# A change to a kernel

A Trainium2 kernel in raw Bass. Each change is traced through the code before it is run; then its result is given, and at the end why.

## The inputs

From the reference program:

~~~python
D_MODEL = 1024
BATCH = 1
SEQ = 512
DEPTH = 2
N_EVEN = (DEPTH + 1) // 2
N_ODD = DEPTH // 2
MLA_HEADS = 8
MLA_Q_RANK = 384
MLA_KV_RANK = 256
MLA_NOPE = 64
MLA_ROPE = 32
MLA_V = 64
MLA_QK = MLA_NOPE + MLA_ROPE
Q_BLOCK = 128
RET_HEADS = 8
RET_DK = 64
RET_DV = 64
RET_CHUNK = 128
RET_DECAY_BASE = 5.0
GLA_HEADS = 4
GLA_DK = 128
GLA_DV = 256
GLA_GATE_RANK = 16
GLA_TAU = 16.0
GLA_CHUNK = 64
D_FF = 2816
CONV_W = 3
ROPE_THETA = 10000.0
EPS = 1e-6
EVEN_SPLIT = (MLA_Q_RANK, MLA_KV_RANK, MLA_ROPE,
              RET_HEADS * RET_DK, RET_HEADS * RET_DK, RET_HEADS * RET_DV, RET_HEADS * RET_DV)
EVEN_IN = MLA_Q_RANK + MLA_KV_RANK + MLA_ROPE + 2 * RET_HEADS * RET_DK + 2 * RET_HEADS * RET_DV
EVEN_OUT = MLA_HEADS * MLA_V + RET_HEADS * RET_DV
ODD_SPLIT = (GLA_HEADS * GLA_DK, GLA_HEADS * GLA_DK, GLA_HEADS * GLA_DV, GLA_HEADS * GLA_DV,
             GLA_GATE_RANK, GLA_GATE_RANK)
ODD_OUT = GLA_HEADS * GLA_DV
D_MIX = D_MODEL
FOX_HEADS = 8
N_GROUPS = 4
def setup_inputs(seed=0):
    out = dict(first_inputs(seed))
    for name, value in second_inputs(seed + 1).items():
        if name != "x":
            out[name + "_2"] = value
    return out
def setup_inputs(seed=0):
    import zlib
    import numpy as np
    out = dict(_drawn_inputs(seed))
    spreads = {}
    factors = {'mla_q_norm': 8.0,
     'mla_kv_norm': 8.0,
     'mla_q_head_norm': 8.0,
     'mla_k_head_norm': 8.0,
     'ret_out_norm': 13.175,
     'gla_b_gate_fwd': 2.996,
     'gla_b_gate_bwd': 3.142,
     'gla_out_norm': 12.255,
     'ffn_conv_b': 2.75,
     's5_a_re_2': 64.0,
     's5_a_im_2': 31.928,
     's5_log_dt_2': 36.304,
     's5_b_re_2': 45.888,
     's5_b_im_2': 49.872,
     's5_c_re_2': 48.296,
     's5_c_im_2': 51.496,
     's5_b_glu_2': 200.0,
     'mlstm_conv_b_2': 48.455,
     'mlstm_i_bias_2': 64.0,
     'moe_b_group_2': 27.109,
     'moe_b_expert_2': 27.149,
     'ffn_norm': 4.205}
    for name, (base, spread) in spreads.items():
        noise = np.random.default_rng([zlib.crc32(name.encode()), seed]).standard_normal(out[name].shape)
        drawn = base * np.exp(spread * noise) if base else spread * noise
        out[name] = jnp.asarray(drawn.astype(out[name].dtype))
    for name, factor in factors.items():
        out[name] = (out[name] * factor).astype(out[name].dtype)
    return out
~~~

## The kernel

This version passes the check below. Parts that the changes do not touch are left out, as marked.

~~~python
from contextlib import ExitStack
import numpy as np
import concourse.bass as bass
from concourse import mybir
ALU = mybir.AluOpType
ACT = mybir.ActivationFunctionType
F32 = mybir.dt.float32
F16 = mybir.dt.float16
U32 = mybir.dt.uint32
I32 = mybir.dt.int32
AX = mybir.AxisListType.X
MUL, ADD, SUB, MAX, MIN = ALU.mult, ALU.add, ALU.subtract, ALU.max, ALU.min
S = 512
D = 1024
# ... lines 15 to 66 left out
class Sig:
    def __init__(self, sem):
        self.sem, self.n, self.at = sem, 0, {}
    def up(self, *event):
        self.n += 1
        self.at[event] = self.n
        return self.sem, 1
    def dma(self, *event):
        self.n += 16
        self.at[event] = self.n
        return self.sem, 16
    def mark(self, *event):
        self.at[event] = self.n
    def past(self, *event):
        return self.sem, self.at[event]
    def now(self):
        return self.sem, self.n
class Count(Sig):
    def past(self, *event):
        return self.sem, 0
# ... lines 87 to 94 left out
    def wait_ge(self, sem, value):
        if self.seen.get(id(sem), 0) < value:
            self.seen[id(sem)] = value
            self.e.wait_ge(sem, value)
# ... lines 99 to 106 left out
class Kernel:
    def __init__(self, nc, ins, out, ctx):
        self.nc, self.ins, self.out, self.ctx = nc, ins, out, ctx
        self.sems, self.sigs, self.kind = {}, {}, Count
        self.X = self.sb("X", [128, KT, S])
        self.T = self.sb("T", [128, NT, S])
        self.AS = self.sb("AS", [128, 2 * KT, S], F16)
        self.raw = self.sb("raw", [128, 2, SLOT])
        self.WS = self.sb("WS", [128, 2, 2, SLOT], F16)
        self.junk = self.sb("junk", [128, 1024], F16)
        self.cols = self.sb("cols", [128, NCOL])
        self.csts = self.sb("csts", [128, NCST])
        self.small = self.sb("small", [128, 320])
        self.sc = self.sb("sc", [128, 96])
        self.wf = self.sb("wf", [128, 64])
        self.PB = [ctx.enter_context(nc.psum_tensor(f"PB{i}", [128, S], F32)) for i in range(8)]
        self.x = [self.X[:, i, :] for i in range(KT)]
        self.h = [self.T[:, 42 + i, :] for i in range(KT)]
        self.wide = self.AS[:, :, :].rearrange("p a b -> p (a b)").bitcast(F32)
        self.wide8 = self.wide.rearrange("p (t s) -> p t s", t=8)
        self.as_hi = [self.AS[:, i, :] for i in range(KT)]
# ... lines 128 to 134 stand in the diff
        if name not in self.sigs:
            if name not in self.sems:
                self.sems[name] = self.ctx.enter_context(self.nc.semaphore(name))
            self.sigs[name] = self.kind(self.sems[name])
        return self.sigs[name]
    def write(self):
        self.kind = Sig
        old, self.sigs = self.sigs, {}
        for name, sig in old.items():
            self.s(name).at.update(sig.at)
# ... lines 145 to 171 left out
    def normed_parts(self, stage, which):
        return Parts(self.as_hi, self.as_lo, self.sc[:, 72 + which:73 + which], self.s(f"dve_{stage}"), "norm",
# ... lines 174 to 177 left out
def sp_load(k, e, w, i):
# ... lines 179 to 184 left out
    e.dma_start(out, k.ins[name][t0:t1].rearrange("t p k c -> p t (k c)")).then_inc(*k.s(f"raw{i % 2}").dma(i))
# ... lines 186 to 195 left out
def pool_sum(k, e, w, i):
# ... lines 197 to 200 left out
    e.partition_all_reduce(ar, st, 128, bass.bass_isa.ReduceOp.add).then_inc(*k.s("pool_split").up("sum", i))
def scale_of(e, w, sig, total, log2n, s, inv, tmp, *event):
    ti, si = tmp.bitcast(I32), s.bitcast(I32)
    e.tensor_scalar(ti, total.bitcast(I32), 23, None, ALU.logical_shift_right).then_inc(*sig.up("exponent", *event))
# ... lines 205 to 319 left out
def act_square_sum(k, e, w, i, a, *event):
    w.wait_ge(*k.s("act_junk").now())
    e.activation(k.junk[:, 0:S], a, ACT.Square, accum_out=k.small[:, 256 + i:257 + i]).then_inc(*k.s("act_junk").up(*event))
# ... lines 323 to 335 left out
    which = NORM_GAIN[stage]
# ... lines 337 to 343 left out
    which = NORM_GAIN[stage]
# ... lines 345 to 356 left out
def pool_total(k, e, w, stage, tag):
    v, g = k.s(f"dve_{stage}"), k.s(f"pool_{stage}")
    w.wait_ge(*v.past("sum", tag))
    e.partition_all_reduce(k.small[:, 289:290], k.small[:, 288:289], 128, bass.bass_isa.ReduceOp.add).then_inc(
# ... lines 361 to 378 left out
def pe_out(k, e, w, stage, name, act, then, free, tile=pe_tile, warm=0):
# ... lines 380 to 442 left out
def setup_sp(k, e, w):
    ones = CST["ones"][0]
    e.dma_start(k.cols[:, :], k.ins["cols"]).then_inc(*k.s("in_cols").dma("cols"))
    e.dma_start(k.cst("ones"), k.ins["csts"][:, ones:ones + 128]).then_inc(*k.s("in_ones").dma("ones"))
    for j in range(2):
        e.dma_start(k.X[:, 4 * j:4 * j + 4, :], k.ins["xT"][512 * j:512 * j + 512, :].rearrange("(t p) s -> p t s", p=128)).then_inc(
            *k.s(f"x_half{j}").dma("x"))
    for q in range(4):
        e.dma_start(k.quarters(0)[1][q], k.ins[CHUNKS[0][0]][q].rearrange("p k c -> p (k c)")).then_inc(*k.s(f"first{q}").dma("w"))
    e.dma_start(k.csts[:, 0:ones], k.ins["csts"][:, 0:ones]).then_inc(*k.s("in_csts").dma("left"))
    e.dma_start(k.csts[:, ones + 128:], k.ins["csts"][:, ones + 128:]).then_inc(*k.s("in_csts").dma("both"))
# ... lines 454 to 483 left out
def even0_tiles(k):
    class At:
# ... lines 486 to 506 left out
        rows = [k.flat(22 + 2 * j, 24 + 2 * j, 768) for j in range(4)]
# ... lines 508 to 523 left out
    PB = k.PB
# ... lines 525 to 716 left out
    PB, H = k.PB, k.h
# ... lines 718 to 910 left out
    PB, H = k.PB, k.h
# ... lines 912 to 961 left out
    e.tensor_copy(m.tmp[5], m.tmp[4].bitcast(I32)).then_inc(*v.up("pos"))
# ... lines 963 to 1135 left out
    e.iota(m.ri, [[1, 896]], base=-384, channel_multiplier=-1).then_inc(*g.up("iota"))
# ... lines 1137 to 1147 left out
        stage, before = f"ffn{layer}", ("even0", "odd0")[layer]
        up, down = f"w_up{layer}", f"w_down{layer}"
# ... lines 1150 to 1168 left out
def s5_pe(k, e, w, t):
# ... lines 1170 to 1182 left out
    if t == S5_KERN:
        w.wait_ge(*v.past("s5_out", 3))
        w.wait_ge(*a.past("s5_turn", 0))
        for c in range(4):
            for z in range(2):
                for q in range(4):
                    st = 32 * (4 * c + q)
                    out = k.PB[4][32 * q:32 * q + 32, 128 * c:128 * c + 128].rearrange("p (j o) -> p j o", j=4)
                    x = e.matmul(out, z5.bb[z][:, st:st + 32], z5.out4[z][:, :, st:st + 32], start=z == 0, stop=z == 1,
                                 skip_group_check=True)
# ... lines 1193 to 1208 left out
def s5_products(k, e, w, t):
    z5 = s5_at(k)
    a, v, p = k.s("act_ffn1"), k.s("dve_ffn1"), k.s("pe_ffn1")
    def drive(s):
        lr, li = (x.unsqueeze(2).to_broadcast([128, 16, 32]) for x in z5.lam[3 - s])
        d0, d1, b0, b1, spare = (by_pair(x) for x in (*z5.drive, *z5.bb, z5.spare))
# ... lines 1215 to 1241 left out
    if t == S5_B:
        zr, zi = (x.unsqueeze(2).to_broadcast([128, 16, 32]) for x in (z5.zr, z5.zi))
        b0, b1, br, bi, spare = (by_pair(x) for x in (*z5.bb, z5.br, z5.bi, z5.spare))
# ... lines 1245 to 1517 left out
def odd0_at(k):
    class At:
# ... lines 1520 to 1528 left out
        at = [k.t(31), k.t(32)]
# ... lines 1530 to 1551 left out
    return k.PB[b[0 if q in (1, 2) else 1]][:, 256 * (q // 2):256 * (q // 2) + 256]
# ... lines 1553 to 1571 left out
def odd0_pe(k, e, w):
    m, p, a, v, g = odd0_at(k), k.s("pe_odd0"), k.s("act_odd0"), k.s("dve_odd0"), k.s("pool_odd0")
    PB = k.PB
# ... lines 1575 to 1667 left out
    for h in range(4):
        intra(h)
        for n in range(8):
# ... lines 1671 to 1677 left out
            if (h, n) == (1, 6):
# ... lines 1679 to 1681 left out
                e.matmul(PB[0][:, 0:1], k.cst("ones"), k.small[:, 288:289], start=True, stop=True).then_inc(*p.up("bound"))
    def free(bank):
        if bank == 4:
            w.wait_ge(*v.past("head", 2, 1))
        elif bank == 5:
            w.wait_ge(*v.past("S", 3, 6, 1))
# ... lines 1688 to 1711 left out
def odd0_act(k, e, w):
    m, p, a, v, g = odd0_at(k), k.s("pe_odd0"), k.s("act_odd0"), k.s("dve_odd0"), k.s("pool_odd0")
    PB, H = k.PB, k.h
# ... lines 1715 to 1787 left out
    def bound(i):
        w.wait_ge(*k.s("act_junk").now())
        e.activation(k.junk[:, 0:S], m.gr[i], ACT.Square, scale=k.col("gla_norm", i), accum_out=k.small[:, 256 + i:257 + i]).then_inc(
# ... lines 1791 to 1813 left out
def odd0_dve(k, e, w):
    m, p, a, v, g = odd0_at(k), k.s("pe_odd0"), k.s("act_odd0"), k.s("dve_odd0"), k.s("pool_odd0")
    PB, H = k.PB, k.h
    act = k.normed_parts("odd0", 2)
    dve_norm(k, e, w, "odd0", "mix_odd", m.tmp)
    def gate(h, s, d):
# ... lines 1820 to 1839 left out
        if s == 6:
# ... lines 1841 to 1844 left out
            if d:
                w.wait_ge(*v.past("at", h, 0))
            e.copy_predicated(m.at[h % 2].rearrange("p (q j) -> p q j", q=4),
                              m.mask[d].unsqueeze(1).to_broadcast([128, 4, 128]),
                              PB[ab][:, :].rearrange("p (q j) -> p q j", q=4)).then_inc(*v.up("at", h, d))
# ... lines 1850 to 1874 left out
    for h in range(4):
        for n in range(8):
            for d in range(2):
# ... lines 1878 to 1882 left out
                if n == 0:
# ... lines 1884 to 1886 left out
                    e.tensor_copy(new, ps).then_inc(*v.up("S", h, n, d))
                elif n < 7:
                    w.wait_ge(*a.past("dec", h, d))
                    w.wait_ge(*v.past("S", h, n - 1, d))
                    if n >= 2:
                        w.wait_ge(*p.past("inter", h, n - 1, d))
                    e.scalar_tensor_tensor(new, old, m.dec[h][d][:, c:c + 1], ps, MUL, ADD).then_inc(*v.up("S", h, n, d))
# ... lines 1894 to 1896 left out
            if (h, n) == (1, 5):
                w.wait_ge(*k.s("act_junk").past("odd0", "mix", 7))
                e.tensor_reduce(k.small[:, 288:289], k.small[:, 256:264], AX, ADD).then_inc(*v.up("sum", "mix"))
            if (h, n) == (1, 7):
                w.wait_ge(*p.past("bound"))
                e.tensor_copy(k.small[:, 289:290], PB[0][:, 0:1]).then_inc(*v.up("bound"))
# ... lines 1903 to 1912 left out
def odd0_pool(k, e, w):
    m, p, a, v, g = odd0_at(k), k.s("pe_odd0"), k.s("act_odd0"), k.s("dve_odd0"), k.s("pool_odd0")
    w.wait_ge(*v.past("lo", "norm", KT - 1))
    e.dma_start(k.flat(40, 42, 1024, 32), k.ins["w_gate"]).then_inc(*k.s("in_gate").dma("w"))
    pool_ahead(k, e, w, "w_odd_qk", range(1))
    for d in range(2):
        e.memset(m.at[d], 0.0).then_inc(*g.up("cleared"))
# ... lines 1920 to 1922 left out
        e.memset(m.chunk[d][:, edge:S:64], 0.0).then_inc(*g.up("chunk"))
# ... lines 1924 to 1957 left out
def pe_layernorm(k, e, w, layer):
    m, stage = moe_at(k, layer), MIXER[layer]
# ... lines 1960 to 1968 left out
    for n in range(2):
        for j in range(4):
            x = e.matmul(k.PB[7][32 * j:32 * j + 32, :], m.gwr[:, 4 * n + j, :], k.x[4 * n + j], start=n == 0, stop=n == 1,
                         skip_group_check=True)
# ... lines 1973 to 1977 left out
def act_layernorm(k, e, w, layer):
    stage = MIXER[layer]
    a, v, p = (k.s(f"{n}_{stage}") for n in ("act", "dve", "pe"))
    w.wait_ge(*p.past("total", 7))
    e.activation(k.t(39), k.PB[3][:, :], ACT.Copy, scale=1.0 / D).then_inc(*a.up("ln_mean"))
# ... lines 1983 to 1988 left out
    act_rstd(k, e, w, k.t(38), k.PB[1][:, :], D, k.col("eps5"), "ln_rstd", sig=a)
def dve_layernorm(k, e, w, layer):
    m, stage = moe_at(k, layer), MIXER[layer]
# ... lines 1992 to 2005 left out
def pool_layernorm(k, e, w, layer, *done):
    m, stage = moe_at(k, layer), MIXER[layer]
    a, v, p, g = (k.s(f"{n}_{stage}") for n in ("act", "dve", "pe", "pool"))
    for event in done:
        w.wait_ge(*event)
    row = 2 * layer
    e.dma_start(k.T[:, 47, 0:160], k.ins[f"w_route{layer}"]).then_inc(*k.s("in_route").dma(layer))
    e.iota(m.slot.bitcast(I32), [[1, S]], base=0, channel_multiplier=0).then_inc(*g.up("slot_int"))
# ... lines 2014 to 2025 stand in the diff
    e.memset(by4(m.fresh)[:, :, 0:1], 0.0).then_inc(*g.up("fresh", 2))
    e.memset(by4(m.fresh64)[:, :, 0:1], 0.0).then_inc(*g.up("fresh", 3))
# ... lines 2028 to 2034 stand in the diff
    w.wait_ge(*a.past("ln_rstd"))
    w.wait_ge(*p.past("parts"))
    for i in range(4, KT):
        e.tensor_tensor(k.x[i], k.x[i], k.t(38), MUL).then_inc(*g.up("ln_scale", i))
def even1_at(k):
    class At:
# ... lines 2041 to 2048 left out
        rows = [k.t(i) for i in (23, 41, 38, 40)]
        low, den, inv = ([k.small[:, a + 4 * i:a + 4 * i + 4] for i in range(2)] for a in (224, 248, 312))
# ... lines 2051 to 2054 left out
        sums, totals, tmp = (k.small[:, a:a + 2] for a in (288, 290, 292))
        hi = [k.t(i).bitcast(F16)[:, 0:S] for i in (36, 37, 39)] + k.as_hi[3:]
        lo = [k.t(i).bitcast(F16)[:, S:2 * S] for i in (36, 37, 39)] + k.as_lo[3:]
# ... lines 2058 to 2061 left out
def s5_at(k):
    class At:
        mag, r, kk, cs, sn, f4, mag4 = (k.small[:, 16 * i:16 * i + 16] for i in range(1, 8))
        dt = k.small[:, 224:240]
        lam = {1: (k.small[:, 128:144], k.small[:, 144:160]), 2: (k.small[:, 160:176], k.small[:, 176:192]),
               3: (k.small[:, 192:208], k.small[:, 208:224]), 4: (dt, mag)}
        t1, t2, nre, den = kk, cs, sn, r
        zr, zi = k.small[:, 240:256], k.small[:, 296:312]
# ... lines 2070 to 2097 left out
def even1_sp(k, e, w):
# ... lines 2099 to 2103 left out
    for h in range(8):
# ... lines 2105 to 2112 left out
        e.dma_start(m.qT[j][0:64, :], m.fq[h // 2][r, :]).then_inc(*k.s(f"in_head{j}").dma(h, "q"))
        e.dma_start(m.kT[j][0:64, :], m.fk[h // 2][r, :]).then_inc(*k.s(f"in_head{j}").dma(h, "k"))
        e.dma_start(m.kT[j][64:65, :], m.cum[h:h + 1, :]).then_inc(*k.s(f"in_head{j}").dma(h))
# ... lines 2116 to 2122 left out
def even1_pe(k, e, w):
    m, z5 = even1_at(k), s5_at(k)
    p, a, v, g = k.s("pe_even1"), k.s("act_even1"), k.s("dve_even1"), k.s("pool_even1")
    PB = k.PB
# ... lines 2127 to 2136 left out
    def drive(z):
# ... lines 2138 to 2143 left out
        for c in range(4):
            for s in range(4):
                for q in range(4):
                    rows = slice(32 * q, 32 * q + 32)
# ... lines 2148 to 2159 left out
    def score(h, i):
# ... lines 2161 to 2164 left out
        else:
            w.wait_ge(*a.past("rows", 3))
        e.matmul(b[:, 0:n], m.qT[h % 2][0:65, 128 * i:n], m.kT[h % 2][0:65, 0:n], start=True, stop=False, skip_group_check=True)
        e.matmul(b[:, 128 * i:n], k.cst("nident"), k.cst("maskn"), start=False, stop=True, skip_group_check=True).then_inc(
            *p.up("score", h, i))
    def turn(h, i):
        w.wait_ge(*a.past("prob", h, i))
        if h == 0 and i < 2:
            w.wait_ge(*a.past("s5_x", 1, 2))
            w.wait_ge(*a.past("rows", 3))
# ... lines 2175 to 2196 left out
    def observe(c):
        w.wait_ge(*v.past(*(("y", c - 1) if c else ("s5_x", 1, 3))))
        for j in range(4):
            for q in range(4):
                rows = slice(32 * q, 32 * q + 32)
                o = 128 * c + 32 * j
                e.matmul(PB[7][rows, 128 * j:S], z5.kern[rows, o:o + 32], m.u[c][rows, 0:S - 128 * j], start=j == 0, stop=False,
                         skip_group_check=True)
        for t in range(4):
            for z in range(2):
                for q in range(4):
                    rows, st = slice(32 * q, 32 * q + 32), 32 * (4 * c + q)
# ... lines 2209 to 2262 left out
def even1_act(k, e, w):
    m, z5 = even1_at(k), s5_at(k)
    p, a, v, g = k.s("pe_even1"), k.s("act_even1"), k.s("dve_even1"), k.s("pool_even1")
    PB = k.PB
# ... lines 2267 to 2311 left out
    for q in range(4):
        act_ahead(k, e, w, "w_in_even_2", 12 + q)
        sc = act_evac(k, e, w, "w_in_even_2", 12, q)
        e.activation(m.vv[q], PB[q][:, :], ACT.Identity, scale=sc).then_inc(*a.up("rows", q))
        act_square(k, e, w, out, q)
        if q:
            w.wait_ge(*a.past("rows", q - 1))
# ... lines 2319 to 2389 left out
def even1_dve(k, e, w):
    m, z5 = even1_at(k), s5_at(k)
    p, a, v, g = k.s("pe_even1"), k.s("act_even1"), k.s("dve_even1"), k.s("pool_even1")
    PB = k.PB
# ... lines 2394 to 2511 left out
    for h in range(8):
# ... lines 2513 to 2532 left out
        if h == 5:
            w.wait_ge(*k.s("act_junk").past("even1", "y", 3))
            e.tensor_reduce(m.sums[:, 0:1], k.small[:, 256:260], AX, ADD).then_inc(*v.up("sum", "y"))
            e.tensor_reduce(m.sums[:, 1:2], k.small[:, 256:264], AX, ADD).then_inc(*v.up("sum", "mix"))
# ... lines 2537 to 2542 left out
def even1_pool(k, e, w):
# ... lines 2544 to 2555 left out
    e.partition_all_reduce(m.totals, m.sums, 128, bass.bass_isa.ReduceOp.add).then_inc(*g.up("total", "mix"))
    pool_ahead(k, e, w, "w_out_even_2", range(8))
    pool_layernorm(k, e, w, 0, p.past("back", 3), v.past("lo", "mix", KT - 1))
NE, NU, NB = 16, 32, 16
ORDER = (0, 1, 2, 15, 3, 4, 14, 5, 6, 13, 7, 8, 12, 9, 11, 10)
LONE = 3
IDS_AFTER = {1: 3, 3: 1, 5: 2}
MIXER = ("even1", "odd1")
# ... lines 2564 to 2575 left out
def experts(n):
    return (2 * ORDER[n], 2 * ORDER[n] + 1) if ORDER[n] < NE // 2 else None
def sp_moe_up(k, e, w, layer, n, u):
    s, x = slot(n, u), experts(n)[u]
    e.dma_start(moe_slots(k, layer)[0][s], k.ins[f"moe_up{layer}"][128 * x:128 * x + 128, :]).then_inc(
        *k.s(f"in_up{s}").dma(layer, n))
def sp_moe_down(k, e, w, layer, n, u):
    s, x = slot(n, u), experts(n)[u]
    e.dma_start(moe_slots(k, layer)[1][s], k.ins[f"moe_down{layer}"][128 * x:128 * x + 128, :]).then_inc(
        *k.s(f"in_down{s}").dma(layer, n))
def sp_moe_weights(k, e, w, layer):
    for n, u in ((0, 0), (0, 1), (1, 0)):
        sp_moe_up(k, e, w, layer, n, u)
        sp_moe_down(k, e, w, layer, n, u)
def sp_moe_fourth(k, e, w, layer):
# ... lines 2591 to 2596 left out
    sp_moe_down(k, e, w, layer, 1, 1)
def moe_at(k, layer):
    class At:
        stage, row = f"moe{layer}", 2 * layer + 1
        gu, dn = moe_slots(k, layer)
        xg = [k.flat(36 + 2 * i, 38 + 2 * i, 1024) for i in range(2)]
        xT = [k.flat(40 + 2 * i, 42 + 2 * i, 1024) for i in range(2)]
        hid, sl, hT = ([k.T[:, t, 256 * i:256 * i + 256] for i in range(2)] for t in (44, 45, 46))
        wr = k.T[:, 47, 0:160].rearrange("p (k e) -> p k e", k=8)
        slot = k.t(48)
        xrow = k.wide.rearrange("p (q d) -> p q d", q=4)
# ... lines 2608 to 2615 stand in the diff
        at, over = (k.T[:, 49, a:a + 64].rearrange("p (q e) -> p q e", q=4) for a in (322, 386))
        pos, rel, w_f = k.T[:, 49, 450:458], k.T[:, 49, 458:466], k.T[:, 49, 466:482]
        fold, gwr = k.T[:, 46, 0:32], k.T[:, 46, 64:320].rearrange("p (k e) -> p k e", k=8)
        bias, parts = k.T[:, 46, 320:340], k.t(44)
        ml, rest, cum64 = (k.T[:, 47, a:a + 64].rearrange("p (q e) -> p q e", q=4) for a in (160, 224, 288))
        before = k.T[:, 46, 384:448].rearrange("p (q e) -> p q e", q=4)
        fresh, cum = k.T[:, 47, 400:416], k.T[:, 47, 416:432]
        own, fresh64 = k.T[:, 47, 432:448], k.T[:, 47, 448:512]
        cmp_ = k.T[:, 45, 0:16 * (NU - NE)].rearrange("p (b e) -> p b e", b=NU - NE)
# ... lines 2625 to 2631 stand in the diff
        junk = k.flat(24, 26, 1024)
        mu, var, neg = (k.small[:, o:o + 4] for o in (80, 84, 92))
    return At
def by4(a):
# ... lines 2636 to 2638 left out
def moe_sp(k, e, w, layer):
    m = moe_at(k, layer)
    p, a, v = (k.s(f"{n}_{m.stage}") for n in ("pe", "act", "dve"))
    for q in range(4):
        w.wait_ge(*a.past("row", q, 1))
        e.dma_start(k.rows_d[layer][128 * q:128 * q + 128, :], m.xrow[:, q, :]).then_inc(*k.s(f"out_row{q}").dma(layer))
    for n in range(NB):
        if n + 2 < NB and experts(n + 2):
# ... lines 2647 to 2672 stand in the diff
    PB = k.PB
    def row(q, half):
        if half:
            w.wait_ge(*a.past("row", q, 0))
# ... lines 2677 to 2683 left out
    e.matmul(m.upto, k.cst("causal"), m.both.rearrange("p q e -> p (q e)"), start=True, stop=False, skip_group_check=True)
    w.wait_ge(*v.past("before", 3))
    e.matmul(m.upto[:, 16:64], k.cst("ones"), m.before[:, 0:3, :].rearrange("p q e -> p (q e)"), start=False, stop=True,
             skip_group_check=True)
    e.matmul(m.all_, k.cst("ones"), m.before[:, 3, :], start=True, stop=True, skip_group_check=True).then_inc(*p.up("count"))
    for q in range(4):
        row(q, 1)
    def ids(r, b0, b1):
        w.wait_ge(*v.past("match", r, 7, 128 if b1 - b0 == 1 else S))
# ... lines 2693 to 2700 stand in the diff
        for half in range(2):
            if b:
                w.wait_ge(*(v if half else a).past("turn", b - 1))
            else:
# ... lines 2705 to 2709 left out
    def up_lone():
        b, s = LONE, slot(LONE, 0)
# ... lines 2712 to 2715 left out
        for c in range(KT):
            gate_up = m.gu[s][:, 512 * c:512 * c + 512].rearrange("p (g h n) -> p h g n", g=2, h=2)
            for u in range(2):
                r = slice(64 * u, 64 * u + 64)
                x = e.matmul(PB[2 + b % 2][r, 0:256], m.xT[b % 2][:, 128 * c:128 * c + 64], gate_up[:, u, :, :], start=c == 0,
                             stop=c == KT - 1, skip_group_check=True)
        x.then_inc(*p.up("up", b))
    def turn_hid_lone():
        b = LONE
# ... lines 2725 to 2727 left out
    def down_lone():
        b, s = LONE, slot(LONE, 0)
# ... lines 2730 to 2733 left out
        for c in range(2):
            for u in range(2):
                r, n = slice(64 * u, 64 * u + 64), 1024 * c + 512 * u
                x = e.matmul(PB[5][r, :], m.hT[b % 2][:, 64 * c:64 * c + 64], m.dn[s][:, n:n + 512], start=c == 0, stop=c == 1,
                             skip_group_check=True)
# ... lines 2739 to 2741 left out
    def up(b):
        for u in range(2):
            w.wait_ge(*k.s(f"in_up{slot(b, u)}" if experts(b) else f"in_more_up{slot(b, u)}").past(layer, b))
        w.wait_ge(*a.past("turn", b))
        w.wait_ge(*v.past("turn", b))
        if b >= 2:
            w.wait_ge(*v.past("hid", b - 2))
        for c in range(KT):
            for u in range(2):
                r = slice(64 * u, 64 * u + 64)
                x = e.matmul(PB[2 + b % 2][r, :], m.xT[b % 2][:, 128 * c + 64 * u:128 * c + 64 * u + 64],
                             m.gu[slot(b, u)][:, 512 * c:512 * c + 512], start=c == 0, stop=c == KT - 1,
                             skip_group_check=True)
        x.then_inc(*p.up("up", b))
# ... lines 2756 to 2762 left out
    def down(b):
        w.wait_ge(*v.past("hT", b))
        for u in range(2):
            w.wait_ge(*k.s(f"in_down{slot(b, u)}" if experts(b) else f"in_more_down{slot(b, u)}").past(layer, b))
        for half in range(2):
            if b:
                w.wait_ge(*(v if half else a).past("down", b - 1))
            if b == LONE + 1 and half == 0:
                w.wait_ge(*v.past("down", LONE))
# ... lines 2772 to 2785 left out
    for b in range(NB):
# ... lines 2787 to 2793 left out
        if b + 1 < NB:
            turn(b + 1)
        if b == LONE + 1:
# ... lines 2797 to 2799 left out
        if b == LONE:
# ... lines 2801 to 2803 left out
    down(NB - 1)
# ... lines 2805 to 2813 left out
def moe_act(k, e, w, layer):
    m = moe_at(k, layer)
    p, a, v, g = (k.s(f"{n}_{m.stage}") for n in ("pe", "act", "dve", "pool"))
    PB = k.PB
    for half in range(2):
        for i in range(4 * half, 4 * half + 4):
            w.wait_ge(*k.s(f"{'pool' if half else 'dve'}_{MIXER[layer]}").past("ln_scale", i))
# ... lines 2821 to 2826 left out
    e.activation(m.less, m.less, ACT.Exp).then_inc(*a.up("exp", 0))
    w.wait_ge(*v.past("less", 1))
    e.activation(m.den, m.den, ACT.Exp).then_inc(*a.up("exp", 1))
    e.preload_act_table_set(SIN_SILU)
    def turn(b):
# ... lines 2832 to 2839 stand in the diff
        if b >= 2:
            w.wait_ge(*k.s(f"out_y{b % 2}").past(layer, b - 2))
        e.activation(m.yst[b % 2][:, 0:512], PB[5][:, :], ACT.Copy).then_inc(*a.up("down", b))
    def silu(b, n):
# ... lines 2844 to 2847 left out
    def down_lone():
        w.wait_ge(*p.past("down", LONE))
        w.wait_ge(*k.s(f"out_y{LONE % 2}").past(layer, LONE - 2))
        e.activation(m.yst[LONE % 2][0:64, 0:512], PB[5][0:64, :], ACT.Copy).then_inc(*a.up("down", LONE))
    turn(0)
    for b in range(NB):
        silu(b, 128 if b == LONE else 256)
        if b + 1 < NB:
            turn(b + 1)
        if b == LONE + 1:
# ... lines 2858 to 2861 left out
    down(NB - 1)
    def weigh(q):
        w.wait_ge(*k.s(f"in_y{2 * q}").past(layer))
# ... lines 2865 to 2867 left out
    for q in range(4):
# ... lines 2869 to 2871 left out
        e.activation(m.neg[:, q:q + 1], m.mu[:, q:q + 1], ACT.Copy, scale=-1.0 / D).then_inc(*a.up("mean", q))
# ... lines 2873 to 2876 left out
        act_root(e, m.var[:, q:q + 1], D, k.col("eps5"), a, q)
# ... lines 2878 to 2880 left out
    for j in range(2):
        w.wait_ge(*k.s(f"out_y{j}").past(layer, NB - 1 - (NB - 1 - j) % 2))
# ... lines 2883 to 2890 left out
def moe_dve(k, e, w, layer):
    m = moe_at(k, layer)
    p, a, v, g = (k.s(f"{n}_{m.stage}") for n in ("pe", "act", "dve", "pool"))
    PB = k.PB
# ... lines 2895 to 2908 left out
    w.wait_ge(*k.s(f"pe_{MIXER[layer]}").past("logits"))
    w.wait_ge(*k.s(f"dve_{MIXER[layer]}").past("shift"))
# ... lines 2911 to 2924 left out
    e.tensor_tensor(m.before[:, 1, :], m.both[:, 0, :], m.both[:, 1, :], ADD).then_inc(*v.up("before", 1))
    e.tensor_copy(m.before[:, 0, :], m.both[:, 0, :]).then_inc(*v.up("before", 0))
    w.wait_ge(*v.now())
    e.tensor_tensor(m.before[:, 2, :], m.before[:, 1, :], m.both[:, 2, :], ADD).then_inc(*v.up("before", 2))
    w.wait_ge(*v.now())
    e.tensor_tensor(m.before[:, 3, :], m.before[:, 2, :], m.both[:, 3, :], ADD).then_inc(*v.up("before", 3))
# ... lines 2931 to 2935 left out
    e.tensor_copy(m.far.bitcast(I32), m.end).then_inc(*v.up("end", 1))
    w.wait_ge(*v.now())
    e.tensor_scalar(m.end.bitcast(I32), m.far.bitcast(I32), 6, None, ALU.logical_shift_right).then_inc(*v.up("end", 2))
    w.wait_ge(*v.now())
    e.tensor_copy(m.more, m.end.bitcast(I32)).then_inc(*v.up("more"))
# ... lines 2941 to 2945 left out
    e.tensor_tensor(m.far, m.far, m.num, SUB).then_inc(*v.up("far", 1))
    w.wait_ge(*v.now())
    e.tensor_scalar(m.far, m.far, float(NE - 1), 64.0, ADD, MUL).then_inc(*v.up("far", 2))
    upto = by4(m.upto)
    w.wait_ge(*k.s(f"pool_{MIXER[layer]}").past("own"))
# ... lines 2951 to 2953 left out
    e.tensor_tensor(m.at, upto, m.own.unsqueeze(1).to_broadcast([128, 4, 16]), ADD).then_inc(*v.up("at", 0))
    w.wait_ge(*v.now())
    e.tensor_tensor(m.at, m.at, m.over, ADD).then_inc(*v.up("at", 1))
    w.wait_ge(*v.now())
    for j, x in enumerate(pairs):
# ... lines 2959 to 2966 stand in the diff
        else:
            w.wait_ge(*p.past("row", 3, 0))
        for i in range(k0, k1):
            if i == 0 and r > 0:
                e.tensor_scalar(m.rel, m.pos, float(512 * r), None, SUB).then_inc(*v.up("rel", r))
                w.wait_ge(*v.now())
            e.tensor_scalar(m.onehot[:, i, c0:c1], m.slot[:, c0:c1], (m.rel if r else m.pos)[:, i:i + 1], None,
# ... lines 2974 to 2988 stand in the diff
        if b >= 2:
            w.wait_ge(*k.s(f"out_y{b % 2}").past(layer, b - 2))
        e.tensor_copy(m.yst[b % 2][:, 512:1024], PB[6][:, :]).then_inc(*v.up("down", b))
    match(0, 0, 8, 0, 128)
    ids(0, 1)
    match(0, 0, 8, 128)
    ids(1, 4)
    for b in range(NU - NE):
        e.tensor_scalar(m.cmp_[:, b, :], m.end, float(b), None, ALU.is_le).then_inc(*v.up("cmp", b))
# ... lines 2998 to 3000 left out
    e.tensor_scalar(m.w_f, m.w_f, 128.0, m.tok[:, 0:1], MUL, ADD).then_inc(*v.up("w_f", 1))
    w.wait_ge(*v.now())
    e.tensor_copy(m.w_i, m.w_f).then_inc(*v.up("w_i"))
# ... lines 3004 to 3023 left out
    def down_lone():
        w.wait_ge(*p.past("down", LONE))
        w.wait_ge(*k.s(f"out_y{LONE % 2}").past(layer, LONE - 2))
        e.tensor_copy(m.yst[LONE % 2][64:128, 0:512], PB[5][64:128, :]).then_inc(*v.up("down", LONE))
# ... lines 3028 to 3048 left out
    for q in range(4):
        a0, a1 = m.y[2 * q], m.y[2 * q + 1]
        w.wait_ge(*k.s(f"in_y{2 * q + 1}").past(layer))
# ... lines 3052 to 3059 left out
    for j in range(2):
        w.wait_ge(*k.s(f"out_y{j}").past(layer, NB - 1 - (NB - 1 - j) % 2))
# ... lines 3062 to 3075 left out
def moe_pool(k, e, w, layer):
    m = moe_at(k, layer)
    p, a, v, g = (k.s(f"{n}_{m.stage}") for n in ("pe", "act", "dve", "pool"))
    def load_x(b):
        if b < NB:
            w.wait_ge(*v.past("ids", ORDER[b]))
# ... lines 3082 to 3085 left out
            at = bass.IndirectOffsetOnAxis(m.x_i[:, ORDER[b]:ORDER[b] + 1], 0)
            e.indirect_dma_start(m.xg[b % 2], None, k.rows_d[layer], at, bounds_check=S - 1, oob_is_err=False).then_inc(
                *k.s(f"in_x{b % 2}").dma(layer, b))
    load_x(0)
# ... lines 3090 to 3095 stand in the diff
            w.wait_ge(*v.past("w_i"))
            w.wait_ge(*p.past("up", b))
            for u in range(1 if b + 2 == LONE else 2):
                s = slot(b + 2, u)
                e.indirect_dma_start(m.gu[s], None, k.ins[f"moe_up{layer}"], more(b + 2, u), bounds_check=128 * NE - 1,
                                     oob_is_err=False).then_inc(*k.s(f"in_more_up{s}").dma(layer, b + 2))
        if b and b + 1 < NB and not experts(b + 1):
            w.wait_ge(*p.past("down", b - 1))
            for u in range(1 if b + 1 == LONE else 2):
# ... lines 3105 to 3118 stand in the diff
        vv = k.T[:, 16:24, :].rearrange("p (q a) b -> p q (a b)", q=4)
        og = [k.t(i) for i in range(24, 32)]
        wg = k.flat(41, 42, 512).rearrange("p (k e) -> p k e", k=8)
        tap = [k.small[:, 32 + 16 * i:48 + 16 * i].rearrange("p (j t) -> p j t", j=4) for i in range(2)]
# ... lines 3123 to 3126 left out
        ac = k.small[:, 0:32].rearrange("p (j h) -> p j h", j=4)
        dd = [k.wide8[:, i, :] for i in range(3)]
        sel = k.wide[0:20, 3 * S:8 * S]
        st = [k.t(i) for i in (34, 35, 36)]
        acc = [k.t(32), k.t(33)]
        rows = (20, 12)
        den = [k.T[0:r, 40, 128 * i:128 * i + 128] for i, r in enumerate(rows)]
        floor = [k.T[0:r, 40, 256 + 128 * i:384 + 128 * i] for i, r in enumerate(rows)]
# ... lines 3135 to 3145 left out
def odd1_pe(k, e, w):
    m, p, a, v, g = odd1_at(k), k.s("pe_odd1"), k.s("act_odd1"), k.s("dve_odd1"), k.s("pool_odd1")
    PB = k.PB
# ... lines 3149 to 3171 left out
    def score(n):
# ... lines 3173 to 3177 left out
        e.matmul(PB[n % 3][:, lo:S], m.qk[8 + h][:, lo:lo + 128], m.qk[h][:, lo:S], start=True, stop=True).then_inc(
            *p.up("score", n))
    def value(n):
# ... lines 3181 to 3183 left out
        if j == 0 and h >= 2:
            w.wait_ge(*v.past("num", h - 2))
# ... lines 3186 to 3188 left out
        e.matmul(b[:, lo:S], m.vv[:, j, 128 * h:128 * h + 128], st[:, lo:S], start=j == 0, stop=j == 3,
                 skip_group_check=True).then_inc(*p.up("value", n))
    def den(n):
# ... lines 3192 to 3198 left out
        e.matmul(PB[5][0:n_rows, 0:128], k.cst("oh20", 128, 19 - r, n_rows), m.acc[h % 2][:, 128 * j:128 * j + 128],
                 start=r == 0, stop=r == n_rows - 1, skip_group_check=True).then_inc(*p.up("den", n))
# ... lines 3201 to 3229 left out
def odd1_act(k, e, w):
    m, p, a, v, g = odd1_at(k), k.s("pe_odd1"), k.s("act_odd1"), k.s("dve_odd1"), k.s("pool_odd1")
    PB, name = k.PB, "w_in_odd_2"
# ... lines 3233 to 3264 left out
    def den(g):
        w.wait_ge(*p.past("den", 31 if g else 4 * EARLY_HEADS - 1))
        e.activation(m.den[g], PB[5][0:m.rows[g], 0:128], ACT.Abs).then_inc(*a.up("den", g))
# ... lines 3268 to 3270 left out
    for n in range(32):
# ... lines 3272 to 3275 left out
        if j < 3:
            e.activation(d[:, mid:S], m.mxb[h][:, mid:S], ACT.Exp, scale=-1.0, bias=m.ac[:, j, h:h + 1]).then_inc(
# ... lines 3278 to 3295 left out
def odd1_dve(k, e, w):
    m, p, a, v, g = odd1_at(k), k.s("pe_odd1"), k.s("act_odd1"), k.s("dve_odd1"), k.s("pool_odd1")
    PB, name = k.PB, "w_in_odd_2"
    act = k.normed_parts("moe0", 5)
    for t in range(16):
# ... lines 3301 to 3308 left out
        for j in range(3):
            s = 3 - j
            w.wait_ge(*(v.now() if j else a.past("conv", t)))
            e.scalar_tensor_tensor(m.qk[t][:, s:S], PB[t % 4][:, 0:S - s], m.tap[(t // 4) % 2][:, j, t % 4:t % 4 + 1],
                                   m.qk[t][:, s:S], MUL, ADD).then_inc(*v.up("conv", t, j))
# ... lines 3314 to 3361 left out
    def add(n):
# ... lines 3363 to 3368 left out
        e.tensor_tensor(m.acc[h % 2][:, lo:S], m.acc[h % 2][:, lo:S], m.st[j - 1][:, lo:S], ADD).then_inc(*v.up("acc", n))
    def num(h):
        w.wait_ge(*p.past("value", 4 * h + 3))
        w.wait_ge(*a.past("decay", 4 * h + 3))
        e.tensor_tensor(k.h[h], PB[3 + h % 2][:, :], m.og[h], MUL).then_inc(*v.up("num", h))
# ... lines 3374 to 3379 left out
    def head(h):
        w.wait_ge(*p.past("spread", h))
        w.wait_ge(*v.past("num", h))
# ... lines 3383 to 3404 left out
def odd1_pool(k, e, w):
# ... lines 3406 to 3408 left out
    e.dma_start(k.flat(41, 42, 512), k.ins["w_mgate"]).then_inc(*k.s("in_mgate").dma("w"))
# ... lines 3410 to 3414 left out
    e.dma_start(k.gate_d[0:8, :], m.mx).then_inc(*k.s("out_mx").dma("odd1"))
    pool_ahead(k, e, w, name, range(20, 24))
    w.wait_ge(*k.s("out_mx").past("odd1"))
    e.dma_start(k.T[:, 42:50, :], k.gate_d[0:8, :].partition_broadcast(128)).then_inc(*k.s("in_mx").dma("odd1"))
    pool_ahead(k, e, w, name, range(24, 29))
    w.wait_ge(*a.past("en"))
    e.dma_start(k.gate_d[8:16, :], m.en).then_inc(*k.s("out_en").dma("odd1"))
    pool_ahead(k, e, w, name, range(29, 32))
    w.wait_ge(*k.s("out_en").past("odd1"))
    for i, (h0, h1) in enumerate(((8, 8 + EARLY_HEADS), (8 + EARLY_HEADS, 16))):
        e.dma_start(m.floor[i], k.gate_d[h0:h1, :].rearrange("h (j c) -> (h j) c", j=4)).then_inc(*k.s(f"in_floor{i}").dma("odd1"))
    w.wait_ge(*k.s("pe_tile").past(name, 31))
    e.dma_start(m.sel, k.ins["sel20"]).then_inc(*k.s("in_sel").dma("odd1"))
# ... lines 3428 to 3430 left out
def finish_sp(k, e, w):
    out = k.out.rearrange("(t p) s -> p t s", p=128)
    sig = k.s("out_x")
    for i in range(0, KT, 2):
        w.wait_ge(*k.s("act_moe1").past("x", i))
        w.wait_ge(*k.s("dve_moe1").past("x", i + 1))
        e.dma_start(out[:, i:i + 2, :], k.X[:, i:i + 2, :]).then_inc(*sig.dma(i))
# ... lines 3438 to 3529 left out
def constants():
    c = np.zeros((128, NCST), np.float32)
    def at(name):
# ... lines 3533 to 3636 left out
        up = a["ffn_w_up"][l]
# ... lines 3638 to 3641 left out
        up = np.concatenate([a["moe_w_gate_2"][l], a["moe_w_up_2"][l]], 2).reshape(16, 8, 128, 512)
        out[f"moe_up{l}"] = np.ascontiguousarray(up.transpose(0, 2, 1, 3)).reshape(16 * 128, 4096)
        down = a["moe_w_down_2"][l].reshape(16, 2, 128, 1024)
# ... lines 3645 to 3679 left out
~~~

## The check

Each version is built for the chip and then run in the instruction-level simulator with its race detector on. The run must end, and the outputs must be finite and agree with the reference within bounds. A version can fail by a data race, a semaphore race, a deadlock, NaN or inf, wrong values, a read of memory that it has not written, or a refusal by the build. The simulator fills memory that was never written with NaN and refuses most reads of bytes that still belong to an earlier tile.

## Change 1, to the kernel above

~~~diff
--- before.py
+++ after.py
@@ -128,7 +128,7 @@
         self.as_lo = [self.AS[:, KT + i, :] for i in range(KT)]
         self.rows_d = [nc.dram_tensor(f"moe_x{i}", (S, D), F32, kind="Internal").ap() for i in range(2)]
         self.gate_d = nc.dram_tensor("mlstm_gates", (16, S), F32, kind="Internal").ap()
-        self.out_d = [nc.dram_tensor(f"moe_y{i}", (16 * 128, D), F32, kind="Internal").ap() for i in range(2)]
+        self.out_d = [nc.dram_tensor(f"moe_y{i}", (2 * S, D), F32, kind="Internal").ap() for i in range(2)]
     def sb(self, name, shape, dt=F32):
         return self.ctx.enter_context(self.nc.sbuf_tensor(name, shape, dt))
     def s(self, name):
@@ -2014,12 +2014,11 @@
     w.wait_ge(*g.now())
     e.tensor_copy(m.slot, m.slot.bitcast(I32)).then_inc(*g.up("slot"))
     e.iota(m.num.bitcast(I32), [[1, NE]], base=0, channel_multiplier=0).then_inc(*g.up("num_int"))
-    e.iota(m.tok.bitcast(I32), [[128, 4]], base=0, channel_multiplier=1).then_inc(*g.up("tok_int"))
+    e.iota(m.tok.bitcast(I32), [[128, 8]], base=0, channel_multiplier=1).then_inc(*g.up("tok_int"))
     e.memset(m.fresh, 1.0).then_inc(*g.up("fresh", 0))
     e.memset(m.fresh64, 1.0).then_inc(*g.up("fresh", 1))
     e.memset(m.one16, 1.0).then_inc(*g.up("one16"))
     e.memset(m.gwr, 0.0).then_inc(*g.up("gain_route_zero"))
-    e.memset(m.xT[0][0:64, :], 0.0).then_inc(*g.up("zero"))
     w.wait_ge(*g.now())
     e.tensor_copy(m.num, m.num.bitcast(I32)).then_inc(*g.up("num_copy"))
     e.tensor_copy(m.tok, m.tok.bitcast(I32)).then_inc(*g.up("tok"))
@@ -2028,7 +2027,9 @@
     w.wait_ge(*g.now())
     e.tensor_scalar(m.tok16, m.tok, -2048.0, None, ADD).then_inc(*g.up("tok16"))
     e.tensor_scalar(m.own, m.num, 64.0, -1.0, MUL, ADD).then_inc(*g.up("own"))
-    e.dma_start(k.out_d[layer][64 * NU - 64:64 * NU, :], m.xT[0][0:64, :]).then_inc(*k.s("out_zero").dma(layer))
+    e.tensor_scalar(m.lone, m.tok[:, 0:1], 64.0, 0.5, ALU.is_ge, MUL).then_inc(*g.up("lone", 0))
+    w.wait_ge(*g.now())
+    e.tensor_scalar(m.lone, m.lone, 2048.0, None, ADD).then_inc(*g.up("lone", 1))
     w.wait_ge(*k.s("in_route").past(layer))
     e.tensor_tensor(m.gwr[:, :, 0:20], m.wr, k.col("lng", 8 * row, n=8).unsqueeze(2).to_broadcast([128, 8, 20]), MUL).then_inc(
         *g.up("gain_route"))
@@ -2608,8 +2609,9 @@
         xflat = k.X[:, :, :].rearrange("p a b -> p (a b)")
         onehot = xflat[:, 0:2048].bitcast(F16).rearrange("p (k s) -> p k s", k=8)
         yst = [k.X[:, 4 + 2 * i:6 + 2 * i, :].rearrange("p a b -> p (a b)") for i in range(2)]
-        num, tok = k.T[:, 49, 0:NE], k.T[:, 49, 32:36]
-        tok16 = k.T[:, 49, 64:66].bitcast(F16)
+        num, tok = k.T[:, 49, 0:NE], k.T[:, 49, 32:40]
+        tok16 = k.T[:, 49, 40:44].bitcast(F16)
+        wrap, lone = k.T[:, 49, 482:486], k.T[:, 49, 486:487]
         one = [k.T[:, 49, 66 + 64 * i:130 + 64 * i].rearrange("p (q e) -> p q e", q=4) for i in range(2)]
         both = k.T[:, 49, 194:258].rearrange("p (q e) -> p q e", q=4)
         more, end, far, one16 = (k.T[:, 49, a:a + 16] for a in (258, 274, 290, 306))
@@ -2625,7 +2627,7 @@
         lg = k.small[:, 0:80].rearrange("p (a b) -> p a b", a=4)
         top0, group, pen, less = k.small[:, 80:84], *(k.small[:, a:a + 16] for a in (84, 100, 116))
         top1, top2, many, den, w1, w2 = (k.small[:, a:a + 4] for a in (132, 136, 140, 144, 148, 152))
-        pos_i, w_i, x_i = (k.small[:, o:o + n].bitcast(U32) for o, n in ((256, 8), (264, NU - NE), (288, NB)))
+        w_i, x_i, y_i = (k.small[:, o:o + n].bitcast(U32) for o, n in ((264, NU - NE), (288, NB), (304, NB)))
         upto, all_ = k.PB[6][:, 0:64], k.PB[6][:, 64:80]
         y = [k.flat(2 * i, 2 * i + 2, 1024) for i in range(8)]
         z = [k.flat(16 + 2 * q, 18 + 2 * q, 1024) for q in range(4)]
@@ -2647,26 +2649,18 @@
             w.wait_ge(*p.past("up", n))
             for u in range(2):
                 sp_moe_up(k, e, w, layer, n + 2, u)
-        if n > 0:
-            sp_moe_out(k, e, w, layer, n - 1)
-            if n + 1 < NB and experts(n + 1):
-                w.wait_ge(*p.past("down", n - 1))
-                for u in range(2):
-                    sp_moe_down(k, e, w, layer, n + 1, u)
-    sp_moe_out(k, e, w, layer, NB - 1)
+        if n > 0 and n + 1 < NB and experts(n + 1):
+            w.wait_ge(*p.past("down", n - 1))
+            for u in range(2):
+                sp_moe_down(k, e, w, layer, n + 1, u)
     w.wait_ge(*p.past("down", NB - 1))
+    for j in range(2):
+        w.wait_ge(*k.s(f"out_y{j}").past(layer, NB - 1 - (NB - 1 - j) % 2))
+    for q in range(4):
+        for i in range(2):
+            r = S * i + 128 * q
+            e.dma_start(m.y[2 * q + i], k.out_d[layer][r:r + 128, :]).then_inc(*k.s(f"in_y{2 * q + i}").dma(layer))
     sp_load(k, e, w, place(LAST_OUT[layer], 7)[0] + 3)
-def sp_moe_out(k, e, w, layer, b):
-    m = moe_at(k, layer)
-    w.wait_ge(*k.s(f"act_{m.stage}").past("down", b))
-    w.wait_ge(*k.s(f"dve_{m.stage}").past("down", b))
-    o = 128 * ORDER[b]
-    if b == LONE:
-        for u in range(2):
-            e.dma_start(k.out_d[layer][o:o + 64, 512 * u:512 * u + 512], m.yst[b % 2][64 * u:64 * u + 64, 0:512]).then_inc(
-                *k.s(f"out_y{b % 2}").dma(layer, b))
-    else:
-        e.dma_start(k.out_d[layer][o:o + 128, :], m.yst[b % 2]).then_inc(*k.s(f"out_y{b % 2}").dma(layer, b))
 def moe_pe(k, e, w, layer):
     m = moe_at(k, layer)
     p, a, v, g = (k.s(f"{n}_{m.stage}") for n in ("pe", "act", "dve", "pool"))
@@ -2693,8 +2687,13 @@
         for b in range(b0, b1):
             c = 128 * (b - 4 * r)
             for i in range(8):
-                x = e.matmul(PB[7][:, b:b + 1], m.onehot[:, i, c:c + 128], m.tok16[:, i % 4:i % 4 + 1], start=i == 0,
-                             stop=i == 7, skip_group_check=True)
+                if b == ORDER[LONE]:
+                    for u in range(2):
+                        x = e.matmul(PB[7][64 * u:64 * u + 64, b:b + 1], m.onehot[:, i, c:c + 64], m.tok16[:, i:i + 1],
+                                     start=i == 0, stop=i == 7, skip_group_check=True)
+                else:
+                    x = e.matmul(PB[7][:, b:b + 1], m.onehot[:, i, c:c + 128], m.tok16[:, i:i + 1], start=i == 0,
+                                 stop=i == 7, skip_group_check=True)
         x.then_inc(*p.up("ids", b1))
     def turn(b):
         w.wait_ge(*k.s(f"in_x{b % 2}").past(layer, b))
@@ -2832,8 +2831,6 @@
         w.wait_ge(*p.past("turn", b, 0))
         if b >= 2:
             w.wait_ge(*p.past("up", b - 2))
-        else:
-            w.wait_ge(*k.s("out_zero").past(layer))
         e.activation(m.xT[b % 2][:, 0:512], PB[0][:, :], ACT.Copy).then_inc(*a.up("turn", b))
     def down(b):
         w.wait_ge(*p.past("down", b, 0))
@@ -2959,8 +2956,6 @@
         e.tensor_tensor(x, x, m.at, MUL).then_inc(*v.up("place", j))
         w.wait_ge(*v.now())
         e.tensor_reduce(m.pos[:, 4 * j:4 * j + 4], x, AX, ADD).then_inc(*v.up("pos", j))
-    w.wait_ge(*v.now())
-    e.tensor_copy(m.pos_i, m.pos).then_inc(*v.up("pos_i"))
     def match(r, k0, k1, c0=0, c1=S):
         if r:
             w.wait_ge(*p.past("ids", 4 * {3: 0, 1: 3, 2: 1}[r] + 4))
@@ -2974,15 +2969,24 @@
                             ALU.is_equal).then_inc(*v.up("match", r, i, c1))
     def ids(b0, b1):
         w.wait_ge(*p.past("ids", b1))
-        e.tensor_scalar(m.x_i[:, b0:b1], PB[7][:, b0:b1], 2048.0, None, ADD).then_inc(*v.up("ids", b0))
+        e.tensor_scalar(m.wrap[:, 0:b1 - b0], PB[7][:, b0:b1], float(S - 2048), float(-S), ALU.is_ge, MUL).then_inc(
+            *v.up("wrap", b0))
+        w.wait_ge(*v.now())
+        e.scalar_tensor_tensor(m.x_i[:, b0:b1], PB[7][:, b0:b1], 2048.0, m.wrap[:, 0:b1 - b0], ADD, ADD).then_inc(
+            *v.up("ids", b0))
         for b in range(b0, b1):
             v.mark("ids", b)
+        n = min(b1, ORDER[LONE])
+        e.tensor_scalar(m.y_i[:, b0:n], PB[7][:, b0:n], 2048.0, None, ADD).then_inc(*v.up("rows", b0))
+        if n < b1:
+            w.wait_ge(*k.s(f"pool_{MIXER[layer]}").past("lone", 1))
+            e.tensor_scalar(m.y_i[:, n:b1], PB[7][:, n:b1], m.lone, 2.0, ADD, MUL).then_inc(*v.up("rows", n))
+        for b in range(b0, b1):
+            v.mark("rows", b)
     def turn(b):
         w.wait_ge(*p.past("turn", b, 1))
         if b >= 2:
             w.wait_ge(*p.past("up", b - 2))
-        else:
-            w.wait_ge(*k.s("out_zero").past(layer))
         e.tensor_copy(m.xT[b % 2][:, 512:1024], PB[1][:, :]).then_inc(*v.up("turn", b))
     def down(b):
         w.wait_ge(*p.past("down", b, 1))
@@ -3090,6 +3094,17 @@
     load_x(1)
     def more(n, u):
         return bass.IndirectOffsetOnAxis(m.w_i[:, 2 * ORDER[n] - NE + u:2 * ORDER[n] - NE + u + 1], 0)
+    def store(b):
+        w.wait_ge(*a.past("down", b))
+        w.wait_ge(*v.past("down", b))
+        at = bass.IndirectOffsetOnAxis(m.y_i[:, ORDER[b]:ORDER[b] + 1], 0)
+        if b == LONE:
+            halves = k.out_d[layer].rearrange("r (u c) -> (r u) c", u=2)
+            e.indirect_dma_start(halves, at, m.yst[b % 2][:, 0:512], None, bounds_check=4 * S - 1, oob_is_err=False).then_inc(
+                *k.s(f"out_y{b % 2}").dma(layer, b))
+        else:
+            e.indirect_dma_start(k.out_d[layer], at, m.yst[b % 2], None, bounds_check=2 * S - 1, oob_is_err=False).then_inc(
+                *k.s(f"out_y{b % 2}").dma(layer, b))
     for b in range(NB):
         load_x(b + 2)
         if b + 2 < NB and not experts(b + 2):
@@ -3105,14 +3120,10 @@
                 s = slot(b + 1, u)
                 e.indirect_dma_start(m.dn[s], None, k.ins[f"moe_down{layer}"], more(b + 1, u), bounds_check=128 * NE - 1,
                                      oob_is_err=False).then_inc(*k.s(f"in_more_down{s}").dma(layer, b + 1))
-    w.wait_ge(*v.past("pos_i"))
-    w.wait_ge(*p.past("down", NB - 1))
-    for j in range(2):
-        w.wait_ge(*k.s(f"out_y{j}").past(layer, NB - 1 - (NB - 1 - j) % 2))
-    for q in range(4):
-        for i in range(2):
-            at = bass.IndirectOffsetOnAxis(m.pos_i[:, 4 * i + q:4 * i + q + 1], 0)
-            e.indirect_dma_start(m.y[2 * q + i], None, k.out_d[layer], at).then_inc(*k.s(f"in_y{2 * q + i}").dma(layer))
+        if b:
+            w.wait_ge(*v.past("rows", ORDER[b - 1]))
+            store(b - 1)
+    store(NB - 1)
 def odd1_at(k):
     class At:
         qk = [k.t(i) for i in range(16)]
~~~

### Trace

1. Hunks in order.
- `out_d`: `(16*128, D)` becomes `(2*S, D)` = 1024 rows.
- `pool_layernorm`: `tok` iota grows to 8 columns; the `m.xT[0]` memset ("zero") goes.
- `pool_layernorm`: the `out_zero` DMA goes; two Pool `tensor_scalar` write `m.lone` (events "lone" 0, 1).
- `moe_at`: `tok` at T49 32:40, `tok16` 40:44, `wrap` 482:486, `lone` 486:487.
- `moe_at`: `pos_i` goes; `y_i` at `small[304:320]`.
- `moe_sp`: `sp_moe_out` goes; waits on `out_y{j}`; eight plain loads into `m.y`, semaphores `in_y0..7`.
- `moe_pe.ids`: `tok16[:, i]` in place of `i % 4`; block `ORDER[LONE]` = 15 is written as two 64-partition matmuls into PB[7].
- `moe_act.turn`: the `out_zero` wait goes.
- `moe_dve`: the `pos_i` copy and one `v.now()` go.
- `moe_dve.ids`: `wrap`, `x_i`, `y_i`, "rows" marks; DVE `turn` loses the `out_zero` wait.
- `moe_pool`: `store(b)`, an indirect scatter on `out_y{b%2}`.
- `moe_pool`: the gathers go; the stores enter the loop.

2. Layout. In T49, `tok16` is 4 words = 8 f16, ending at 44, below `one` at 66. `w_f` ends at 482, then `wrap` and `lone` end at 487, below 512. In `small`, `x_i` is 288:304 and `y_i` 304:320, the end of `[128, 320]`. Columns 304:320 overlap `zi` (296:312) and even1's `inv` (312:320). Both belong to stages before the MoE, and `x_i` already covers 296:304. The last readers of `zi` and `inv` are left out. The first `y_i` write follows PE "ids", which follows DVE "match", which follows the `"logits"` wait at the end of the mixer, so it lands after those stages.

3. Index values. `tok[p, i] = p + 128i`, 0..1023, and `tok16 = tok - 2048` spans -2048..-1025, integers exact in f16. `pos` column `4j+q` holds choice j of token `128q+p`, so onehot row i encodes `512j + token`. A filled slot gives PB7 = tok - 2048. `wrap` is -512 when PB7 >= -1536, that is tok >= 512. Token 700 - 512 = 188 for tok 700; tok 5 gives 5. An empty slot gives PB7 = 0, `x_i` = 1536 > 511, skipped, and `y_i` = 2048 > 1023, skipped. The loads use `r = S*i + 128*q`: `y[2q+i]` gets choice i of tokens 128q.., matching the old `pos_i[:, 4*i+q]`. Widths of `ids` calls are 1 or up to 4, within `wrap`'s 4 columns.

4. Lone block. `ids(12,16)`: n = 15, `y_i[:, 12:15]` is plain and `y_i[:, 15]` = (PB7 + lone)*2. `lone` is 2048 for p < 64 and 2048.5 for p >= 64, exact in fp32, so the index is 2*tok or 2*tok+1. The view `(r u) c` has 2048 rows of 512; `yst[0:64, 0:512]` holds columns 0:512 and `yst[64:128, 0:512]` columns 512:1024, as `down_lone` writes them. Empty slots give 4096 or 4097 > 2047. Both halves use onehot columns `c:c+64` with c = 384. `x_i[64:128, 15]` now repeats the tokens where it was out of range; `up_lone` reads only `128c:128c+64`, so nothing changes.

5. PSUM bits in PB[7]. Does the second `start=True` clear the first group? The Trainium skill, "PSUM — Partial Sum Buffer", says first_mm clears the bank only on the quadrants written and that groups in different quadrants are independent. u=0 writes quadrants 0-1, u=1 quadrants 2-3. Columns 12..14 finish before block 15 starts, and only bits are cleared, so their data stays readable. Both matmuls use all 128 rows, so they are column tiles, not row tiles.

6. New operands. Each DVE instruction takes one tensor input from PSUM; `wrap` and `lone` sit in SBUF at partition 0. `w.wait_ge(*v.now())` orders `wrap` write before its read. The next `wrap` write, in `ids(1,4)`, is a write after that read: DVE first waits for PE "ids" 4, and PE raises it only after its wait on the last of the eight `match` instructions that follow `ids(0,1)`. `m.lone` is written on Pool, with `g.now()` between its two steps and `past("lone", 1)` before the DVE read. The Pool `tensor_scalar` with `is_ge, MUL` is a new pairing; the Trainium skill does not say which pairs Pool accepts, so this stays a build risk. `tok` is ready behind the `g.now()` ahead of "tok16".

7. Removed waits. The removed `v.now()` ordered "pos" before the first `match`, which reads `m.pos` as a pointer scalar. Is "pos" 1 now read unsynchronised? The first call is `match(0, 0, 8, 0, 128)`; its only wait is `p.past("row", 3, 0)`, and those rows come before "count" or near it on PE, carrying no knowledge of "pos". In the old code, `v.now()` stood before the `pos_i` copy: it raised the DVE's waited value to ("pos", 1), covering both reduces. In the new code, ("pos", 0) is covered by the `v.now()` inside j = 1, taken after "place" 1. ("pos", 1), writing `m.pos[:, 4:8]`, is the last increment, and no wait follows it. `match` i = 0 reads `pos[:, 0:1]`, covered; i = 4 reads `pos[:, 4:5]` four instructions later, with no `v` wait in the loop for r = 0, since `i == 0 and r > 0` is false.

8. Can the PE wait close step 7? The printed `moe_pe` order is `row(q, 0)` side, the `upto` matmuls, "count", `row(q, 1)`, then `ids`. "pos" depends on `m.upto`, produced at "count"; PE waits on no DVE event after "before" 3 until `ids`, which waits on "match". So ("row", 3, 0) cannot follow ("pos", 1). The hunks show the text from the reduce through `def match` to the `else`, and the lines between `match`, `ids`, `turn`, `down` definitions and `match(0, 0, 8, 0, 128)` are printed or in the diff with no top-level wait. The Trainium skill, "VectorE: DVE Perf Modes", says the drain does not make a same-engine read-after-write safe, with exactly a `tensor_reduce` result used as a scalar read stale; it adds that one intervening op removed it on silicon. No semaphore orders the pair, though, so write of `pos[:, 4:8]` and read at i = 4 are unordered in the program.

9. Stores. `store(b-1)` waits ACT and DVE "down", and "rows" for b-1 = 0..14. `store(15)` reads `y_i[:, 10]` without a "rows" wait; block 11 (b = 14) shares the mark from `ids(8,12)`, already waited. `out_y` counts: one DMA per block, and block b+2 is issued only after "down" b+2, which waits block b's store, so one is in flight per semaphore. No cycle: "down" b-1 needs nothing Pool issues after iteration b.

10. Final loads. SP waits `out_y0` block 14 and `out_y1` block 15; earlier stores are covered through the chain in step 9. Are all 1024 rows written? Each token-choice with a slot writes its row; whether any choice lands in slots 1984..2047, formerly zeroed, depends on the left-out `far`/`over` lines. That would be met only later. The `out_zero` waits went with their DMA; the mixer ordering they carried is kept through "ln_scale".

11. Weighing. Index arithmetic, PSUM bits and semaphore counts close. The unordered DVE write of `m.pos[:, 4:8]` against `match` i = 4 arises on every schedule in the first MoE layer, ahead of any `out_d` read. The Pool pairing is a lesser build risk. The forecast is a data race on `m.pos`.

Verdict before the run: it fails with a data race (chance of passing: 14 in 100).

### Result

The version failed with a data race.

~~~text
RaceCondition: Single-core race (core 0)
READ(T) without proper synchronization with prior op WRITE(T) which is DVE instruction #1824, but this READ is only synchronized with DVE instructions through #1823.
Prior Instruction I-18178 : DVE TensorReduce wait:S[dve_moe0]>=38 out=[dt.float32@T_set+25542:[[25600, 128], [1, 4]]] in=[dt.float32@T_set+25218:[[25600, 128], [16, 4], [1, 16]]] op=AluOpType.add axis=AxisListType.X  update:S[dve_moe0]++1
Current Instruction I-18183 : DVE TensorScalarPtr out=[dt.float16@X_set+2048:[[8192, 128], [1, 128]]] in=[dt.float32@T_set+24576:[[25600, 128], [1, 128]], dt.float32@T_set+25542:[[25600, 128], [1, 1]]] op0=AluOpType.is_equal reverse0=False op1=AluOpType.bypass reverse1=False apply_transpose=False is_tensor_scalar_addr=False is_scalar_tensor_tensor=False is_tensor_tensor_scan=False negate_second_output=False  update:S[dve_moe0]++1
~~~

## Trying a fix

Step 7 found this fault. DVE #1824, I-18178, is the "pos" 1 reduce at T offset 25542; I-18183 reads that column as its scalar in `match` i = 4, synchronized only through #1823. The change removed the `v.now()` wait between them, together with the `pos_i` copy.

~~~diff
--- before.py
+++ after.py
@@ -2957,4 +2957,5 @@
         w.wait_ge(*v.now())
         e.tensor_reduce(m.pos[:, 4 * j:4 * j + 4], x, AX, ADD).then_inc(*v.up("pos", j))
+    w.wait_ge(*v.now())
     def match(r, k0, k1, c0=0, c1=S):
         if r:
~~~

After the loop `v.now()` names the "pos" 1 increment, so every later `match`, and the `rel` subtraction, reads finished columns of `m.pos`. The wait needs only an earlier DVE instruction, so it adds no deadlock, count or space. The build already accepted the Pool `is_ge, MUL` pairing. What remains is what the first fault may have hidden: two indirect stores in flight into `out_d`, rows left unwritten, and the new index values. Chance of passing: 77 in 100.

The patched version passed the check.

The run confirms that the restored `w.wait_ge(*v.now())` removes the race and that no second fault was hidden behind it in the simulator; the patched version was not run on a chip. It is a real wait on the j = 1 reduce, so it cures the fault. It also holds `match` i = 0 to 3, which read only `pos[:, 0:4]`, as the version before the change did. Nothing of the change is given up.

## Why change 1 failed

The rule is that a same-engine read of an earlier VectorE result needs a wait that covers that write, or an explicit drain. The Trainium skill, "VectorE: DVE Perf Modes", supports it in part: it says the per-op DRAIN does not make a same-engine read-after-write safe. Before the change, the wait ahead of the `pos_i` copy protected every `match` too.

The same page measured stale reads for consecutive ops and says one intervening DVE op removed them. Four `is_equal` ops intervene here, so a chip may well read the right values. That rests on a measurement and is no guarantee, and only the wait orders the pair.

The trace in hindsight. The forecast was right. Step 7 decided it, and step 8 ruled out the PE wait, with the position of `row(q, 0)` taken from left-out lines.

Step 2 leaned on left-out readers of `zi` and `inv`, and step 10 on left-out `far`/`over` lines. The patched version keeps the `y_i` layout, the Pool `is_ge, MUL` pair and the loads from `out_d`. The build doubt in step 6 is therefore settled, and the doubts in steps 2 and 10 are settled for the simulator on these inputs.

To carry over. When a change deletes a wait such as `w.wait_ge(*v.now())`, list every earlier write which the wait covered. Check that each later reader, pointer scalars included, is still ordered after that write by a semaphore wait or an explicit drain.
